# A change to a kernel

A Trainium2 kernel in raw Bass. Each change is traced through the code before it is run; then its result is given, and at the end why.

## The inputs

From the reference program:

~~~python
D_MODEL = 2048
BATCH = 1
SEQ = 512
DEPTH = 1
DEC_BATCH = 1
DEC_SEQ = 32
PAST_LEN = 256
CHUNK = 64
N_META = 16
MIX_WIDTH = D_MODEL
HEAD_DIM = 128
ATTN_WIDTH = MIX_WIDTH // 2
CONV_WIDTH = MIX_WIDTH - ATTN_WIDTH
N_HEADS = ATTN_WIDTH // HEAD_DIM
CONV_GROUP = 128
CONV_K = 3
D_FF = ((8 * D_MODEL // 3 + 255) // 256) * 256
IN_WIDTH = 3 * ATTN_WIDTH + 3 * CONV_WIDTH
SPLITS = [ATTN_WIDTH, 2 * ATTN_WIDTH, 3 * ATTN_WIDTH, 3 * ATTN_WIDTH + CONV_WIDTH, 3 * ATTN_WIDTH + 2 * CONV_WIDTH]
Q_BLOCK = 128
EPS = 1e-6
SB_SCALE = HEAD_DIM ** -0.5
kernel_name = "hymba_stickbreak_shortconv_stream_step"
_drawn_inputs = setup_inputs
def setup_inputs(seed: int = 0) -> dict:
    key = jax.random.key(seed)
    ks = jax.random.split(key, 20)
    f32 = jnp.float32
    def nrm(k, shape, scale):
        return jax.random.normal(k, shape, f32) * scale
    def gain(k, shape):
        return 1.0 + 0.05 * jax.random.normal(k, shape, f32)
    return {
        "x_prompt": nrm(ks[0], (BATCH, SEQ, D_MODEL), 1.0),
        "x_sample": nrm(ks[1], (DEC_BATCH, DEC_SEQ, D_MODEL), 1.0),
        "cache_k": nrm(ks[2], (DEPTH, DEC_BATCH, PAST_LEN, N_HEADS, HEAD_DIM), 1.0),
        "cache_v": nrm(ks[3], (DEPTH, DEC_BATCH, PAST_LEN, N_HEADS, HEAD_DIM), 1.0),
        "state_conv": nrm(ks[4], (DEPTH, DEC_BATCH, CONV_K - 1, CONV_WIDTH), 1.0),
        "meta": nrm(ks[5], (N_META, D_MODEL), 1.0),
        "w_in": nrm(ks[6], (DEPTH, D_MODEL, IN_WIDTH), D_MODEL ** -0.5),
        "w_out": nrm(ks[7], (DEPTH, MIX_WIDTH, D_MODEL), MIX_WIDTH ** -0.5),
        "conv_w": nrm(ks[8], (DEPTH, CONV_K, CONV_WIDTH), CONV_K ** -0.5),
        "g_pre_mix": gain(ks[9], (DEPTH, D_MODEL)),
        "g_post_mix": gain(ks[10], (DEPTH, D_MODEL)),
        "g_attn_out": gain(ks[11], (DEPTH, ATTN_WIDTH)),
        "g_conv_out": gain(ks[12], (DEPTH, CONV_WIDTH)),
        "g_pre_ffn": gain(ks[13], (DEPTH, D_MODEL)),
        "g_post_ffn": gain(ks[14], (DEPTH, D_MODEL)),
        "w_gate": nrm(ks[15], (DEPTH, D_MODEL, D_FF), D_MODEL ** -0.5),
        "w_up": nrm(ks[16], (DEPTH, D_MODEL, D_FF), D_MODEL ** -0.5),
        "w_down": nrm(ks[17], (DEPTH, D_FF, D_MODEL), D_FF ** -0.5),
    }
def setup_inputs(seed=0):
    import zlib
    import numpy as np
    out = dict(_drawn_inputs(seed))
    spreads = {}
    factors = {}
    for name, (base, spread) in spreads.items():
        noise = np.random.default_rng([zlib.crc32(name.encode()), seed]).standard_normal(out[name].shape)
        drawn = base * np.exp(spread * noise) if base else spread * noise
        out[name] = __import__('jax').numpy.asarray(drawn.astype(out[name].dtype))
    for name, factor in factors.items():
        out[name] = (out[name] * factor).astype(out[name].dtype)
    return out
~~~

## The kernel

This version passes the check below. Parts that the changes do not touch are left out, as marked.

~~~python
from contextlib import ExitStack
import concourse.bass as bass
from concourse import mybir
F32 = mybir.dt.float32
F32R = mybir.dt.float32r
ALU = mybir.AluOpType
ACT = mybir.ActivationFunctionType
P = 128
EPS = 1e-6
def build_layer(nc, x_prompt, x_sample, cache_k, cache_v, state_conv, meta, w_in, w_out, conv_w,
                g_pre_mix, g_post_mix, g_attn_out, g_conv_out, g_pre_ffn, g_post_ffn,
                w_gate, w_up, w_down,
# ... lines 13 to 30 left out
    QB = MAIN // P
# ... lines 32 to 72 left out
    with ExitStack() as ctx:
# ... lines 74 to 77 left out
        def sem(name):
            return ctx.enter_context(nc.semaphore(name))
# ... lines 80 to 96 left out
        neg1_r = sb_at("neg1", 211648, [P, P], F32R)
        neg1 = neg1_r[:, :].bitcast(F32)
# ... lines 99 to 132 left out
        m1, u2, m7 = ([sb_at(f"{name}_{odd}", (at, at_odd)[odd], [P, TH]) for odd in range(2)]
# ... lines 134 to 169 left out
        ps = ctx.enter_context(nc.psum_tensor("ps", [P, 8, 512], F32))
        acc = [ps[:, 2 * s:2 * s + 2, 0:HALF] for s in range(2)]
        acc_late = [ps[:, 2 * s:2 * s + 2, 0:LHALF] for s in range(2)]
        def x_bank(c, j):
            n = P if j < QB else TAIL + TS
            return ps[:, 2 + 2 * (c % 3) + j // 3, (j % 3) * P:(j % 3) * P + n]
        bank_a, bank_b, bank_c, bank_d = (ps[:, 4 + j, :] for j in range(4))
        score_banks = [bank_a, bank_b, bank_c]
        x_loaded = [[sem(f"x_loaded{j}_{h}") for h in range(3)] for j in range(QB + 1)]
        cols_loaded = sem("cols_loaded")
        const_ready = sem("const_ready")
        pool_step = sem("pool_step")
# ... lines 182 to 310 left out
        def turned_bank(u, is_y):
            return ps[:, 1 + turn_no(u, is_y) % 7, :]
# ... lines 313 to 399 left out
        def step_bank(step, letter):
            return ps[:, 4 * (step % 2) + "acb".index(letter), 0:TH]
        def quarter(buf, t, n):
            return buf[:, ((1, 2), (0, 3))[t][n], :]
        def down_banks(d, q):
            pair = {"a": 3 * (d % 2), "c": 1, "b": 2}["acababa"[q]]
            return ps[:, 2 * pair:2 * pair + 2, 0:TH]
# ... lines 407 to 409 left out
        def _(sp):
# ... lines 411 to 463 left out
            for p in range(HEADS // 2, (HEADS + GROUPS) // 2):
                load_pair(p, CONV_COLS)
            def load_out(q):
                at_col = q % (KC // 2) * 2 * P
                for k in range(4):
                    load((4, q, T_OUT), k, w_out_v[:, TK * (k % 2):TK * (k % 2 + 1),
                                                   at_col + k // 2 * P:at_col + (k // 2 + 1) * P])
            for q in range(2):
                load_out(q)
            sp.wait_ge(mixed, HEADS + GROUPS)
            sp.wait_ge(conv_stored, 32)
            sp.wait_ge(k_stored, 48 * HEADS)
            for j in range(2):
                sp.wait_ge(v_stored[j], 48 * HEADS // 2)
            for j in range(RING):
                sp.wait_ge(h_stored[j], 16 * (KC // RING))
            for q in range(2, KC):
                load_out(q)
                if q < 6:
                    c0 = 4 * (q - 2)
                    sp.dma_start(resid[:, c0:c0 + 4, :], h_scr[:, c0:c0 + 4, :]).then_inc(h_loaded, 16)
            for k in range(PRE):
                load((4, KC, T_OUT), k, gate_up[k // 2][:, TK * (k % 2):TK * (k % 2 + 1), 0:P])
            def load_panel(step, half):
                _, loaded, _ = panel_of(step, half)
                if step < STEPS:
                    src = gate_up[step % 2][:, KH * half:KH * (half + 1), step // 2 * 2 * P:(step // 2 + 1) * 2 * P]
                else:
                    b, m = (step - STEPS) // NQ, (step - STEPS) % NQ
                    src = w_down_v[:, half, first_pair[b]:first_pair[b + 1], 4 * P * m:4 * P * (m + 1)]
                sp.dma_start(panel_view(step, half), src).then_inc(loaded, 16)
            sp.wait_ge(lo_ready, T_FF)
            load_panel(0, 0)
            load_panel(0, 1)
            def store_hidden(j):
                sp.wait_ge(hid_split, j + 1)
                for part, src in enumerate((hid_hi, hid_lo)):
                    sp.dma_start(ff_scr[part][:, :, j, :], src[:, :, :].bitcast(F32)).then_inc(hid_stored, 16)
            for step in range(1, ALL):
                if step == 1:
                    sp.wait_ge(tile_lo, ring(0, T1) + 1)
                elif step > 2:
                    sp.wait_ge(tile_lo, ring(step - 2, B22) + 1)
                load_panel(step, 0)
                if step == 1:
                    sp.wait_ge(xs_lo, 6)
                    sp.wait_ge(s_made, 4)
                else:
                    sp.wait_ge(tile_lo, ring(step - 1, T1) + 1)
                load_panel(step, 1)
                if step == LAST + 3:
                    store_hidden(FF // 2 - 1)
                if step > 3 and step % 2 == 0 and step // 2 - 2 < FF // 2 - 1:
                    store_hidden(step // 2 - 2)
                if step == ALL - NQ + 1:
                    sp.wait_ge(product_done, 7 * (ALL - NQ))
                    sp.dma_start(h2_back[:, :, :], h_scr[:, :, LATE]).then_inc(h2_back_loaded, 16)
            for u in range(UNITS):
                g, j = u // (QB + 1), u % (QB + 1)
                n, f = rows_of(j), slice(4 * P * g, 4 * P * (g + 1))
                sp.wait_ge(y_made, u + 1)
                out = y_prompt[0][j * P:(j + 1) * P, f] if j < QB else y_sample[0][:, f]
                sp.dma_start(out, y_tok[0:n, j, f]).then_inc(y_stored, 16)
            sp.wait_ge(y_stored, 16 * UNITS)
        @block.tensor
        def _(pe):
            acts = (act_hi, act_lo)
            halves_of_tile = (list(range(TK // 2)), list(range(TK // 2, TK)))
            def chunk(phase, k, no, points, late=False):
                if not known(no) or no >= 2:
                    pe.wait_ge(chunk_copied, no - 1)
                out = (acc_late if late or phase[0] != PAIR_T else acc)[(k // 2) % 2]
                for half in range(2):
                    pe.wait_ge(lo_ready, tile_no(phase, k + half) + 1)
                    for part in range(2):
                        mm = multiply((k + half) % SLOTS, TK, P, 0, *acts, TK * half, out,
                                      halves_of_tile[part], half == 0, half == 1)
                        if part == 0:
                            points[2 * half]()
                    mm.then_inc((first_used, chunk_done)[half], 1)
# ... lines 544 to 549 stand in the diff
                    if c >= 3:
                        pe.wait_ge(h_left, c - 2)
                        pe.wait_ge(h_right, c - 2)
                    if c == 2:
                        pe.wait_ge(cols_ready, 1)
                    for j in range(QB + 1):
                        if c in x_parts:
# ... lines 557 to 563 stand in the diff
                if c >= 3:
                    k = c - 3
                    if k % TK == 0:
                        pe.wait_ge(lo_ready, k // TK + 1)
                    pe.wait_ge(x_ready, k + 1)
                    mm = multiply(k // TK, TK, P, 0, act_hi, act_lo, k // TK * TK, acc[0], [k % TK],
                                  k < TK, k >= TK)
                    if k % TK == TK - 1:
                        mm.then_inc((first_used, chunk_done)[k // TK], 1)
            pe.wait_ge(h_left, KC)
            pe.wait_ge(h_right, KC)
            def input_sums():
                pe.wait_ge(diag_ready, 1)
                for j in range(QB + 1):
                    n = P if j < QB else TAIL + TS
                    mm = nc.tensor.matmul((bank_a, bank_b)[j // 4][:, j % 4 * P:j % 4 * P + n], neg1[0:n, :],
                                          buf_e[0:n, j * P:j * P + n], start=j % 4 == 0, stop=True,
                                          skip_group_check=True)
                mm.then_inc(ms_ready, 1)
            def row_sums(added_up, made, total, square):
                pe.wait_ge(added_up, KC - 1)
                for part, x in enumerate((total, square)):
                    if part:
                        pe.wait_ge(made, KC)
                    for h, bank in enumerate((bank_a, bank_b)):
                        mm = nc.tensor.matmul(bank[:, 0:LHALF], neg1[:, :], x[:, h * LHALF:(h + 1) * LHALF],
                                              start=part == 0, stop=part == 1)
                mm.then_inc(ms_ready, 1)
            def into(out, w, x, start=False):
                return nc.tensor.matmul(out, w, x, start=start, stop=True, skip_group_check=True)
            def scores(a):
                pe.wait_ge(chunk_copied, 3 * a + 3)
                pe.wait_ge(kc_copied, a + 1)
                if known(a) and a == 0:
                    pe.wait_ge(bank_b_clear, 1)
                else:
                    pe.wait_ge(o_copied, a)
                into(bank_a, kT[:, 0:P], qT[:, NMETA:TP], start=True)
                into(bank_b[:, 0:queries_of[1]], kT[:, P:2 * P], qT[:, P:TP], start=True)
                into(bank_c[:, 0:B3 - B2], kT[:, 2 * P:3 * P], qT[:, 2 * P:TP], start=True)
                into(bank_c[:, B3 - B2:ZW - B2], kT[:, 3 * P:4 * P], qT[:, 3 * P:TP])
                for j in range(2):
                    at_b = BC - B1 + j * TS
                    into(bank_b[:, at_b:at_b + TS], kcT[:, j * P:(j + 1) * P], qT[:, TP:T])
                into(bank_b[0:TAIL, BTT - B1:BANK], kT[:, MAIN:TP], qT[:, MAIN:TP])
                into(bank_b[0:TS, BNN - B1:BTT - B1], kT[:, TP:T], qT[:, TP:T]).then_inc(z_ready, 1)
            def exponents(a):
                pe.wait_ge(sp_split, a + 1)
                def wide_sum(out, w, at_z, n):
                    into(out, w, sp_hi[:, at_z:at_z + n])
                    into(out, w, sp_lo[:, at_z:at_z + n])
                wide_sum(bank_a, tri_r, 0, BANK)
                wide_sum(bank_b[:, 0:BNN - B1], tri_r, B1, BNN - B1)
                wide_sum(bank_c[:, 0:ZW - B2], tri_r, B2, ZW - B2)
                into(bank_b[0:TAIL, BTT - B1:BANK], tri[0:TAIL, 0:TAIL], relu[0:TAIL, BTT:B2])
                into(bank_b[0:TS, BNN - B1:BTT - B1], tri[0:TS, 0:TS], relu[0:TS, BNN:BTT])
                def last_queries(i, n):
                    end = key_block_at[i] % BANK + queries_of[i]
                    return score_banks[key_block_at[i] // BANK][:, end - n:end]
                for j in range(1, QB):
                    n = queries_of[j]
                    for i in range(j):
                        if n >= 256:
                            wide_sum(last_queries(i, n), neg1_r[:, :], key_block_at[j], n)
                        else:
                            into(last_queries(i, n), neg1, relu[:, key_block_at[j]:key_block_at[j] + n])
                for i in range(QB):
                    into(last_queries(i, TAIL), neg1[0:TAIL, :], relu[0:TAIL, BTT:B2])
                into(bank_b[:, BC - B1:BC - B1 + TS], neg1, relu[:, BC + TS:BC + 2 * TS])
                new = relu[0:TS, BNN:BTT]
                into(bank_b[:, BC - B1:BNN - B1].rearrange("p (b n) -> p b n", b=2), neg1[0:TS, :],
                     new.unsqueeze(1).broadcast_to([TS, 2, TS])).then_inc(e_ready, 1)
            def attend(a, par, bank_free):
                pe.wait_ge(w_ready, a + 1)
                pe.wait_ge(ends_copied, a + 1)
                pe.wait_ge(vc_loaded, 16 * (a + 1))
                pe.wait_ge(*bank_free)
                v = vtok[:, par]
                for j in range(QB):
                    n = queries_of[j]
# ... lines 644 to 649 left out
            def norm_main(n, *bank_free):
                pe.wait_ge(sq_split, n + 1)
                pe.wait_ge(*bank_free)
                into(bank_d, neg1_r[:, :], sq_hi, start=True)
                into(bank_d, neg1_r[:, :], sq_lo).then_inc(n1_ready, 1)
            def norm_ends(n, bank=None):
# ... lines 656 to 658 left out
                into(bank[:, 256:256 + TS], neg1, buf_e[:, TP:T], start=True)\
# ... lines 660 to 744 left out
            def out_part(e, half, ks):
# ... lines 746 to 748 left out
                for k in ks:
                    c = TK * half + k
                    for w, part in ((hi, 0), (hi, 1), (lo, 0)):
                        x = mx_lo[t][:, (c + 1) % KC, :] if part else mx_hi[t][:, c, :]
                        mm = nc.tensor.matmul(ps[:, n % 4, 0:TH], w[:, k, :], x,
                                              start=c == 0 and w is hi and part == 0,
                                              stop=c == KC - 1 and w is lo, skip_group_check=True)
                if ks[-1] == TK - 1:
                    mm.then_inc((first_used, chunk_done)[half], 1)
            def out_sums(t):
                for part, (x, added_up) in enumerate(((buf_g[:, tokens_of(t)], (sq_added, (KC - 1) * (t + 1))),
# ... lines 760 to 762 left out
                    mm = nc.tensor.matmul(ps[:, 4 + 2 * t, 0:TH], neg1[:, :], x, start=part == 0, stop=part == 1)
# ... lines 764 to 777 left out
            for e in range(2, 2 * KC):
# ... lines 779 to 787 left out
                if e == KC + 9:
                    pe.wait_ge(h2_summed, 4)
                    nc.tensor.matmul(ps[:, 5, 0:TH], neg1[:, :], h2_sq[0][:, 0, :], start=True, stop=True)\
                        .then_inc(ms_ready, 1)
            out_sums(1)
            def pre_product(k):
# ... lines 794 to 798 left out
                for c in range(KH):
                    for w, part in ((hi, 0), (hi, 1), (lo, 0)):
                        mm = nc.tensor.matmul(step_bank(step, "ac"[q]), w[:, c, :], xs[q][:, part, c, :],
                                              start=c == 0 and w is hi and part == 0, stop=c == KH - 1 and w is lo,
                                              skip_group_check=True)
                mm.then_inc(product_done, 1)
            def h2_sums(g):
                pe.wait_ge(h2_squared, 4 + g + 1)
                for c in range(4 * g, 4 * g + 4):
                    mm = nc.tensor.matmul(ps[:, 7, 0:TH], neg1[:, :], h2_sq[1][:, c, :], start=c == 0, stop=c == KC - 1)
                if g == 3:
                    mm.then_inc(ms_ready, 1)
            def keep_busy(n):
                for _ in range(n):
                    nc.tensor.matmul(ps[:, 3, 0:TH], neg1_r[:, :], xs[A11][:, 0, 0, :], start=True, stop=True,
                                     skip_group_check=True)
# ... lines 815 to 828 left out
            def product(out, i, x, begins, ends):
                hi, lo = tile_of(t_hi, i), tile_of(t_lo, i)
                for k in range(KH):
                    for w, part in ((hi, 0), (hi, 1), (lo, 0)):
                        mm = nc.tensor.matmul(out, w[:, k, :], xs[x][:, part, k, :],
                                              start=begins and k == 0 and w is hi and part == 0,
                                              stop=k == KH - 1 and w is lo, skip_group_check=True)
# ... lines 836 to 861 left out
            for d in range(DSTEPS):
                b, m = d // NQ, d % NQ
                for q in range(7):
# ... lines 865 to 885 left out
                    for n in range(2):
                        for k in range(KBS[b]):
                            for w, part in ((hi, 0), (hi, 1), (lo, 0)):
                                mm = nc.tensor.matmul(out[:, n, :], w[:, k, n * P:(n + 1) * P], xd[:, slot, part, k, :],
                                                      start=q in (B11, B21, T3) and k == 0 and w is hi and part == 0,
                                                      stop=k == KBS[b] - 1 and w is lo, skip_group_check=True)
                    mm.then_inc(product_done, 1)
            def token_sums(x, begins=False, ends=False):
                for j in range(QB + 1):
                    n = rows_of(j)
                    mm = nc.tensor.matmul(ps[0:n, 0, j:j + 1], x[:, j * P:j * P + n], neg1[:, 0:1],
                                          start=begins and j == 0, stop=ends, skip_group_check=True)
# ... lines 898 to 931 left out
        def _(act):
# ... lines 933 to 940 left out
                act.dma_start(dst, cache[:, :, bass.ds(i, 1), :].rearrange("p j h d -> p (j h) d"))\
                   .then_inc(done, 16)
            def store_head(prompt, sample, i, src, done):
                act.dma_start(prompt[bass.ds(i, 1), 0:MAIN, :].rearrange("h (j p) d -> p (h j) d", p=P),
                              src[:, 0:QB, :]).then_inc(done, 16)
                act.dma_start(prompt[bass.ds(i, 1), MAIN:TP, :].rearrange("h p d -> p (h d)"),
                              src[0:TAIL, QB, :]).then_inc(done, 16)
                act.dma_start(sample[bass.ds(i, 1), :, :].rearrange("h p d -> p (h d)"),
                              src[0:TS, QB + 1, :]).then_inc(done, 16)
            def make_rstd(r):
                act.wait_ge(ms_ready, r + 1)
                if r:
                    out = rstd[:, tokens_of((r - 1) // 2)]
                    A(out, ps[:, 3 + r, 0:TH], ACT.Ln, scale=-1.0 / D, bias=eps[:, 0:1]).then_inc(ms_log, 1)
                else:
                    out = rstd[:, 0:T]
                    A(out[:, 0:MAIN], bank_a[:, 0:MAIN], ACT.Ln, scale=-1.0 / D, bias=eps[:, 0:1])
                    A(out[:, MAIN:T], bank_b[:, 0:T - MAIN], ACT.Ln, scale=-1.0 / D, bias=eps[:, 0:1])\
                        .then_inc(ms_log, 1)
                act.wait_ge(ms_log, r + 1)
                A(out, out, ACT.Exp, scale=-0.5).then_inc(rstd_ready, 1)
            def load_log_table(r):
                A(sq_sums[:, 1, r:r + 1], eps[:, 0:1], ACT.Ln)
            def norm_log_main(n):
                act.wait_ge(n1_ready, n + 1)
                A(buf_e[:, NMETA:TP], bank_d, ACT.Ln, scale=-1.0 / P, bias=eps[:, 0:1])\
                    .then_inc(n1_log, 1)
            def norm_finish(n, bank=bank_d):
                act.wait_ge(n2_ready, n + 1)
                A(buf_e[:, TP:T], bank[:, 256:256 + TS], ACT.Ln, scale=-1.0 / P, bias=eps[:, 0:1])\
                    .then_inc(n2_log, 1)
                act.wait_ge(n2_log, n + 1)
                A(buf_e[:, LATE], buf_e[:, LATE], ACT.Exp, scale=-0.5).then_inc(norm_ready, 1)
            parts = ((bank_a, 0, 512), (bank_b, 512, 512), (bank_c, B2, ZW - B2))
            def soft_begin(a):
                act.wait_ge(z_ready, a + 1)
                for bank, at_z, n in parts:
                    A(soft[:, at_z:at_z + n], bank[:, 0:n], ACT.Abs)
                for bank, at_z, n in parts:
                    last = A(relu[:, at_z:at_z + n], bank[:, 0:n], ACT.Relu)
                last.then_inc(abs_ready, 1)
            def soft_finish(a):
                act.wait_ge(abs_ready, a + 1)
                A(soft, soft, ACT.Exp, scale=-1.0).then_inc(exp_ready, 1)
                act.wait_ge(exp_ready, a + 1)
                A(soft, soft, ACT.Ln, bias=1.0).then_inc(log_ready, 1)
            def softplus_high(a):
                act.wait_ge(sp_ready, a + 1)
                A(sp_hi, relu, ACT.Copy).then_inc(sp_hi_ready, 1)
            def weights_of(a):
                act.wait_ge(e_ready, a + 1)
                for bank, at_z, n in parts:
                    last = A(soft[:, at_z:at_z + n], bank[:, 0:n], ACT.Exp)
                last.then_inc(w_made, 1)
            def square_mix(src, n, ready):
                act.wait_ge(*ready)
                if not known(n) or n > 0:
                    act.wait_ge(mixed, n)
                A(buf_e[:, LATE], src[:, LATE], ACT.Square).then_inc(sq_ready, 1)
                act.wait_ge(sq_ready, n + 1)
                A(sq_hi, buf_e[:, NMETA:TP], ACT.Copy).then_inc(sq_hi_ready, 1)
            def square_row(src, out, made, added_up, c):
                if not known(c) or c > 1:
                    act.wait_ge(added_up, c - 1)
                if len(src.shape) == 3:
                    out = out.rearrange("p (h t) -> p h t", h=2)
                A(out, src, ACT.Square).then_inc(made, 1)
            for at_col, rows in ((C_STATE, state_conv[0, 0]), (C_CONVW, conv_w[0]),
                                 (C_PREMIX, g_pre_mix), (C_POSTMIX, g_post_mix),
                                 (C_ATTN, g_attn_out), (C_CONV, g_conv_out),
                                 (C_PREFFN, g_pre_ffn), (C_POSTFFN, g_post_ffn)):
                rows = rows.rearrange("a (g p) -> (a g) p", p=P)
                act.dma_start(col_rows[at_col:at_col + rows.shape[0], :], rows).then_inc(cols_loaded, 16)
            def square_x(h, j):
                n = P if j < QB else TAIL + TS
                k = (QB + 1) * h + j
                for part in ((0, 1), (2,))[h]:
                    act.wait_ge(x_loaded[j][part], 32 if j in (0, QB) else 16)
                if k >= 2:
                    act.wait_ge(x_squared, k - 1)
                A(squares_out[0:n, k % 2, :],
                  x_tok[j][0:n, h * D // 2:(h + 1) * D // 2], ACT.Square,
                  accum_out=sq_sums[0:n, h, j:j + 1]).then_inc(x_squared, 1)
            act.wait_ge(const_ready, 4)
            A(rstd[:, 0:1], eps[:, 0:1], ACT.Copy)
            def copy_right(c):
                act.wait_ge(x_turned, c + 1)
                if c >= RING:
                    act.wait_ge(h_stored[c % RING], 16 * (c // RING))
                    act.wait_ge(x_ready, c - RING + 1)
                A(h_ring[:, c % RING, 3 * P:T], ps[:, 3 + 2 * (c % 3), 0:T - 3 * P], ACT.Copy)\
                    .then_inc(h_right, 1)
            copy_right(0)
            round_weights((PAIR_T, 0, 0), 0)
            for c in range(KC):
                s = c % RING
                if c + 1 < KC:
                    copy_right(c + 1)
                if c == 0:
                    act.wait_ge(cols_ready, 1)
                act.wait_ge(h_left, c + 1)
                act.wait_ge(h_right, c + 1)
                A(act_hi[:, c, :], h_ring[:, s, :], ACT.Copy, scale=cols[:, C_PREMIX + c:C_PREMIX + c + 1])\
                    .then_inc(x_hi_ready, 1)
                if c % 2:
                    square_x(c // 2 // (QB + 1), c // 2 % (QB + 1))
                if c in (6, 12):
                    round_weights((PAIR_T, 0, 0), c // 6)
            for j in range(KC // 2 - QB - 1, QB + 1):
                square_x(1, j)
            def head(p, u, i, has_attention, has_norm):
                a, n = i - 1, i - 2
                for s in range(6):
                    if s == 1 and has_attention:
                        soft_finish(a)
                        if has_norm:
                            norm_finish(n)
                    round_weights((PAIR_T, p, 0), 6 * u + s + LEAD)
                    if s == 0:
                        if has_attention:
                            act.wait_ge(kc_turned, i)
                        else:
                            act.wait_ge(x_squared, 2 * (QB + 1))
                            for j in range(RING):
                                act.wait_ge(h_stored[j], 16 * (KC // RING))
                        load_cache(kc_v, i, kc_tok, kc_loaded)
                        if has_norm:
                            norm_log_main(n)
                        if has_attention:
                            soft_begin(a)
                    if s == 1:
                        if not has_attention:
                            make_rstd(0)
                        if has_attention:
                            softplus_high(a)
                            act.wait_ge(ends_copied, a + 1)
                            store_head(kp, ks, a, ktok, k_stored)
                            store_head(vp, vs, a, vtok[:, (u + 1) % 2], v_stored[(u + 1) % 2])
                    if s == 3 and has_attention:
                        weights_of(a)
                    if s == 4:
                        if has_attention:
                            square_mix(buf_g[:, :], a, (o_copied, a + 1))
                            act.wait_ge(o_ready, i)
                        load_cache(vc_v, i, vc, vc_loaded)
            def group(p, u, i, first_pair=False):
                last = HEADS - 1
                for s in range(6):
                    if s == 1 and first_pair and u == 0:
                        soft_finish(last)
                        norm_finish(last - 1)
                    round_weights((PAIR_T, p, 0), 6 * u + s + LEAD)
                    if first_pair and u == 0:
                        if s == 0:
                            norm_log_main(last - 1)
                            soft_begin(last)
                        if s == 1:
                            softplus_high(last)
                            act.wait_ge(ends_copied, HEADS)
                            store_head(kp, ks, last, ktok, k_stored)
                            store_head(vp, vs, last, vtok[:, last % 2], v_stored[last % 2])
                        if s == 3:
                            weights_of(last)
                        if s == 4:
                            square_mix(buf_g[:, :], last, (o_copied, HEADS))
                        continue
                    if first_pair and s == 0:
# ... lines 1108 to 1164 left out
            for e in range(2 * KC):
# ... lines 1166 to 1177 left out
                A(squares[n % 2][:, t * TH:(t + 1) * TH], ps[:, n % 4, 0:TH], ACT.Square).then_inc(sq_made, 1)
# ... lines 1179 to 1331 left out
            A(rstd_tok, ps[:, 0, 0:QB + 1], ACT.Ln, scale=-1.0 / D, bias=eps[:, 0:1]).then_inc(ms_log, 1)
# ... lines 1333 to 1337 left out
        def _(dve):
# ... lines 1339 to 1408 left out
            V.memset(sq_sums[:, :, :], 0.0).then_inc(const_ready, 1)
            def copy_left(c):
# ... lines 1411 to 1413 left out
                V.tensor_copy(h_ring[:, c % RING, 0:3 * P], ps[:, 2 + 2 * (c % 3), 0:3 * P])\
# ... lines 1415 to 1582 left out
            for e in range(2 * KC):
# ... lines 1584 to 1591 left out
                V.tensor_scalar(wide_c[:, n, tokens_of(t)], ps[:, n % 4, 0:TH], column(n + C_POSTMIX), None, ALU.mult)\
# ... lines 1593 to 1743 left out
                combine(step + 1, T1)
                c22(step)
                combine(step + 1, T2)
                if step:
                    tile_rest(ring(step + 1, B21))
                c21(step)
                combine(step + 1, T3)
                tile_rest(ring(step + 1, T2))
            def take_down(d, q):
                t, n, before = {B11: (0, 0, None), B21: (0, 0, B11), T2: (1, 0, None), T3: (1, 1, None),
                                T1: (1, 1, T3), T4: (1, 0, T2), B22: (0, 1, None)}[q]
                c = 4 * (d % NQ) + 2 * n
                y = y_parts[c // KH][:, c % KH:c % KH + 2, t * TH:(t + 1) * TH]
                dve.wait_ge(product_done, 7 * (STEPS + d) + q + 1)
                if d == KH // 4 and q == B11:
                    dve.wait_ge(hid_stored, 32 * (FF // 2))
                if before is not None:
                    dve.wait_ge(y_added, 7 * d + before + 1)
                elif d >= NQ:
                    dve.wait_ge(y_added, 7 * (d - NQ) + 7)
                if before is None and d < NQ:
                    V.tensor_copy(y, down_banks(d, q)).then_inc(y_added, 1)
                else:
                    V.tensor_tensor(y, down_banks(d, q), y, ALU.add).then_inc(y_added, 1)
            for d in range(DSTEPS):
                step = STEPS + d
                more = step + 1 < ALL
                if d:
                    take_down(d - 1, B22)
                if d == DSTEPS - 1:
                    dve.wait_ge(y_added, 7 * d)
                    V.memset(ps[:, 0, 0:QB + 1], 0.0).then_inc(sums_clear, 1)
                tile_rest(ring(step, T3))
                combine(step, T4)
                if d == 0:
                    times_gate(LAST)
                take_down(d, B11)
                tile_rest(ring(step, T1))
                take_down(d, B21)
                tile_rest(ring(step, T4))
                if d == 1:
                    hidden_rest(FF // 2 - 1)
                take_down(d, T2)
                tile_rest(ring(step, B22))
                if d == 0:
                    times_gate_rest(LAST)
                    hidden_sums(FF // 2 - 1)
                take_down(d, T3)
                if d == 0:
                    more_hidden_sums(FF // 2 - 1)
                if more:
                    tile_rest(ring(step + 1, B11))
                    combine(step + 1, T1)
                take_down(d, T1)
                if more:
                    combine(step + 1, T2)
                    tile_rest(ring(step + 1, B21))
                take_down(d, T4)
                if more:
                    combine(step + 1, T3)
                    tile_rest(ring(step + 1, T2))
            take_down(DSTEPS - 1, B22)
            dve.wait_ge(last_squared, 2)
            V.tensor_tensor(y_sq_last[:, 3, :], y_sq_last[:, 2, :], y_sq_last[:, 3, :], ALU.add).then_inc(last_added, 1)
            dve.wait_ge(rstd_ready, 6)
            for u in range(UNITS):
                g, j = u // (QB + 1), u % (QB + 1)
                n, f = rows_of(j), slice(4 * P * g, 4 * P * (g + 1))
                dve.wait_ge(h_copied, u + 1)
                dve.wait_ge(y_turned, u + 1)
                V.scalar_tensor_tensor(out=y_tok[0:n, j, f], in0=turned_bank(u, 1)[0:n, :], scalar=rstd_tok[0:n, j:j + 1],
                                       in1=y_tok[0:n, j, f], op0=ALU.mult, op1=ALU.add).then_inc(y_made, 1)
        def add_square(pool, total, square, made, added_up, c):
            pool.wait_ge(made, c + 1)
            if c == 0:
                ins = nc.gpsimd.tensor_copy(total, square)
            else:
                pool.wait_ge(added_up, c)
                ins = nc.gpsimd.tensor_tensor(total, total, square, ALU.add)
            ins.then_inc(added_up, 1)
        @block.gpsimd
        def _(pool):
            G = nc.gpsimd
            G.memset(neg1, -1.0).then_inc(const_ready, 1)
            G.memset(ident[:, :], 0.0).then_inc(pool_step, 1)
            pool.wait_ge(pool_step, 1)
            G.affine_select(out=ident[:, :], in_=ident[:, :], compare_op=ALU.not_equal, fill=1.0, base=0,
                            pattern=[[-1, P]], channel_multiplier=1).then_inc(const_ready, 1)
            pool.wait_ge(const_ready, 3)
            G.affine_select(out=tri_r[:, :], in_=neg1, compare_op=ALU.is_ge, fill=0.0, base=0,
                            pattern=[[-1, P]], channel_multiplier=1).then_inc(const_ready, 1)
            for k in range(1, LEAD):
                pool.wait_ge(lo_ready, k)
                rest_of_weights((PAIR_T, 0, 0), k, nc.gpsimd)
            def mask(buf, made, ready, heads):
                pool.wait_ge(x_squared, 2 * (QB + 1))
                pool.wait_ge(made, heads)
                for at_z, n, first in ((0, P, NMETA), (B1, P, 0), (B3, P, 0), (B2, P, 0), (BTT, TAIL, 0),
                                       (BNN, TS, 0)):
                    x = buf[0:n, at_z:at_z + n]
                    last = G.affine_select(out=x, in_=x, compare_op=ALU.is_gt, fill=0.0, base=first,
                                           pattern=[[1, n]], channel_multiplier=-1)
                last.then_inc(ready, 1)
            for heads in range(1, HEADS + 1):
                mask(relu, sp_made, sp_ready, heads)
                mask(soft, w_made, w_ready, heads)
            for c in range(TK):
                pool.wait_ge(mix_hi, c + 1)
                G.tensor_tensor(mx_lo[0][:, c + 1, :], wide_c[:, c, tokens_of(0)], mx_hi[0][:, c, :].bitcast(F32),
                                ALU.subtract).then_inc(mix_split[0], 1)
            for t in range(2):
                for c in range(KC - 1):
                    total, square = buf_g[:, tokens_of(t)], squares[c % 2][:, t * TH:(t + 1) * TH]
                    pool.wait_ge(sq_made, KC * t + c + 1)
                    if c == 0:
                        ins = G.tensor_copy(total, square)
                    else:
                        pool.wait_ge(sq_added, (KC - 1) * t + c)
                        ins = G.tensor_tensor(total, total, square, ALU.add)
                    ins.then_inc(sq_added, 1)
            for c in range(LASTC):
                add_square(pool, y_sq_sum[:, :], y_sq[c % 2][:, :], y_squared, y_sq_added, c)
_INS = ["x_prompt", "x_sample", "cache_k", "cache_v", "state_conv", "meta", "w_in", "w_out", "conv_w",
        "g_pre_mix", "g_post_mix", "g_attn_out", "g_conv_out", "g_pre_ffn", "g_post_ffn",
        "w_gate", "w_up", "w_down"]
def kernel(**inputs):
    import numpy as _np
    import concourse.bacc as _bacc
    from concourse import mybir as _mybir
    from concourse.bass_utils import run_bass_kernel_spmd as _run
    arrays = {f"in_{n}_dram": _np.ascontiguousarray(inputs[n]) for n in _INS}
    nc = _bacc.Bacc("TRN2", target_bir_lowering=False, num_devices=1)
    args = [nc.dram_tensor(n, a.shape, _mybir.dt.from_np(a.dtype), kind="ExternalInput").ap()
            for n, a in arrays.items()]
    _, seq, d = inputs["x_prompt"].shape
    _, ts, _ = inputs["x_sample"].shape
    tp = inputs["meta"].shape[0] + seq
    depth, _, _, heads, hd = inputs["cache_k"].shape
    state = inputs["state_conv"].shape
    outs = [(1, seq, d), (1, ts, d), (depth, 1, tp, heads, hd), (depth, 1, tp, heads, hd), state,
            (depth, 1, ts, heads, hd), (depth, 1, ts, heads, hd), state]
    for i, shape in enumerate(outs):
        args.append(nc.dram_tensor(f"out_{i}_dram", shape, _mybir.dt.float32, kind="ExternalOutput").ap())
    args.append(nc.dram_tensor("h_scratch", (128, d // 128, tp + ts), _mybir.dt.float32, kind="Internal").ap())
    build_layer(nc, *args)
    r = _run(nc, [arrays], core_ids=[0])
    return tuple(r.results[0][f"out_{i}_dram"] for i in range(len(outs)))
~~~

## The check

Each version is built for the chip and then run in the instruction-level simulator with its race detector on. The run must end, and the outputs must be finite and agree with the reference within bounds. A version can fail by a data race, a semaphore race, a deadlock, NaN or inf, wrong values, a read of memory that it has not written, or a refusal by the build. The simulator fills memory that was never written with NaN and refuses most reads of bytes that still belong to an earlier tile.

## Change 1, to the kernel above

~~~diff
--- before.py
+++ after.py
@@ -544,6 +544,12 @@
                     points[2 * half + 1]()
             def turn(out, src, n):
                 return nc.tensor.transpose(out, src, ident[0:n, 0:n])
+            def keep_busy_first(n):
+                for _ in range(n):
+                    nc.tensor.matmul(ps[:, 0, 0:P], neg1_r[:, :], neg1_r[:, :], start=True, stop=True,
+                                     skip_group_check=True)
+            pe.wait_ge(const_ready, 2)
+            keep_busy_first(28)
             pe.wait_ge(const_ready, 4)
             for c in range(KC + 3):
                 if c < KC:
@@ -557,7 +563,11 @@
                             pe.wait_ge(x_loaded[j][x_parts.index(c)], 32 if j in (0, QB) else 16)
                         n = P if j < QB else TAIL + TS
                         mm = turn(x_bank(c, j), x_tok[j][0:n, c * P:(c + 1) * P], n)
+                        if c == 0 and j < QB:
+                            keep_busy_first(6)
                     mm.then_inc(x_turned, 1)
+                    if c < 3:
+                        keep_busy_first(6)
                 if c == 1:
                     pe.wait_ge(cols_loaded, 16 * 8)
                     turn(bank_d[:, 0:NCOL], col_rows, NCOL).then_inc(cols_turned, 1)
~~~

### Trace

1. The diff, hunk by hunk.
   - Hunk 1 defines `keep_busy_first(n)`: matmuls of `neg1_r` by `neg1_r` into `ps[:, 0, 0:P]` (bank 0, 128 columns).
   - It adds `pe.wait_ge(const_ready, 2)` and 28 such matmuls ahead of the existing `pe.wait_ge(const_ready, 4)`.
   - Hunk 2 adds six matmuls after each transpose with `c == 0 and j < QB`, and six more after `x_turned` is incremented for c = 0, 1, 2.

2. Operands. `neg1_r` is `sb_at("neg1", 211648, [P, P], F32R)`, 512 bytes per partition. Both operands are F32R, 128 by 128, and start at partition 0. The output is 128 fp32 columns, 512 bytes of a 2 KiB bank. Existing code already uses `neg1_r[:, :]` as the stationary operand against F32R data, and the kernel memsets these bytes through the F32 view `neg1`. The operands' shapes and memories are legal for TensorE. No new space is taken.

3. Does bank 0 hold anything that these writes could spoil? With QB = 512/128 = 4, `x_bank(c, j)` uses bank `2 + 2 * (c % 3) + j // 3`. That is banks 2 and 3 for c = 0, 4 and 5 for c = 1, and 6 and 7 for c = 2. `bank_d` is bank 7. Bank 0 belongs to `acc[0]`, whose first use in this loop is `multiply(...)` at `if c >= 3:`, with k = 0 and beginning argument `k < TK`. The last keep-busy group runs in the c = 2 trip, before c = 3, on the same engine. The Trainium skill's PSUM page says matmuls start and complete in program order, so their writes land in that order. The body of `multiply` is left out; its beginning argument is true at k = 0. No printed early reader touches bank 0: `copy_left` reads bank 2 + 2*(c%3), and `copy_right` reads bank 3 + 2*(c%3).

4. Do the inserted matmuls disturb a transpose or its increment? At c = 0 they follow j = 0, 1, 2, 3 but not j = 4. The loop assigns `mm = turn(...)` each trip, and the helper returns nothing to `mm`, so `mm.then_inc(x_turned, 1)` still hangs on the j = 4 transpose. `x_turned` still gets one increment per c. Bank 0's zero region is separate from banks 2 to 7, so the `start=True` clears cannot affect transpose banks. This closes.

5. Can any of this hang? `const_ready` at 2 requires nothing from TensorE: the printed Pool increments before its own wait are `G.memset(neg1, -1.0)` and the `affine_select` of `ident`, and `pool_step` is raised by Pool itself. The transposes keep their `x_loaded` waits. No new cycle appears.

6. Which increments meet the new wait? The printed ones on `const_ready` are four:
   - Pool: `G.memset(neg1, -1.0).then_inc(const_ready, 1)`.
   - Pool, after `pool.wait_ge(pool_step, 1)`: the `affine_select` into `ident`.
   - VectorE: `V.memset(sq_sums[:, :, :], 0.0).then_inc(const_ready, 1)`.
   - Pool, after `pool.wait_ge(const_ready, 3)`: the `affine_select` into `tri_r`.
   The earlier VectorE lines are left out, but the totals 3 and 4 in the older waits fit exactly these four.

7. Are the older waits unambiguous? Pool's wait for 3 needs neg1, ident and sq_sums, because tri is issued only after it. The waits for 4 on TensorE and ScalarE need all four. Each names one set of increments, whatever the speed of the engines.

8. Is the wait for 2 equally unambiguous? Three increments can arrive before tri: neg1 and ident from Pool, and sq_sums from VectorE. Nothing printed orders the VectorE memset against either Pool instruction. If VectorE is quick, the value 2 is neg1 plus sq_sums. If it is slow, the value 2 is neg1 plus ident. So different increments can satisfy the same wait, on two unsynchronised engines.

9. Does the ambiguity expose `neg1` itself? With Pool completing neg1 before ident, any two of the three include neg1, so its bytes would be present and the values right. The ident increment also sits behind `pool_step`. The count therefore gives usable data by arithmetic, and a wrong value is not the likely symptom. The wait nevertheless does not identify its producers: the VectorE increment can stand in for the ident one. That is the semaphore race the check lists, and the later wait for 4 comes after the 28 matmuls, too late to settle it.

10. Weighing. Bank 0, the transposes and the progress of the engines hold. The fault met first is `pe.wait_ge(const_ready, 2)`, whose value can be formed by neg1 with ident or by neg1 with sq_sums. The ambiguity stands in the code, although every such pair contains neg1; a detector that judges only the data order would let it pass. The forecast is a reported semaphore race on `const_ready`.

Verdict before the run: it fails with a semaphore race (chance of passing: 32 in 100).

### Result

The version failed with a semaphore race.

~~~text
SemaphoreRace: Pool (I-28079) increments semaphore 116:const_ready from 2 to 3 and is not ordered after PE (I-911)'s wait for it >= 2, which can be met by DVE (I-24208) (incremented it to 2) and also by this update: on hardware the wait may pass after either.
~~~

## Trying a fix

Step 8 found it. `pe.wait_ge(const_ready, 2)` is PE (I-911); DVE (I-24208), the `sq_sums` memset, raised the count to 2, and Pool (I-28079), the `ident` `affine_select`, raised it from 2 to 3. Waiting for 3 names one set of increments, as Pool's own wait does.

~~~diff
--- before.py
+++ after.py
@@ -549,5 +549,5 @@
                     nc.tensor.matmul(ps[:, 0, 0:P], neg1_r[:, :], neg1_r[:, :], start=True, stop=True,
                                      skip_group_check=True)
-            pe.wait_ge(const_ready, 2)
+            pe.wait_ge(const_ready, 3)
             keep_busy_first(28)
             pe.wait_ge(const_ready, 4)
~~~

The count 3 needs `neg1`, `ident` and `sq_sums`. Only the `tri_r` increment remains, and Pool issues it after waiting for those same three, so it is ordered after every increment that the new wait counts. No deadlock arises: the older wait for 4 already needed them. What remains is a fault the race may have hidden, such as a left-out user of bank 0 or something in the inserted matmuls; neither shows in the printed lines. Chance of passing: 90 in 100.

The patched version passed the check.

The run confirms that the wait for 3 raises no race or deadlock and that the outputs agree; the patched version was not run on a chip. The patch cures the fault but adds more order than needed: the 28 matmuls read only `neg1`, yet now wait for `ident` and the `sq_sums` memset as well, and of the four increments only that of `tri_r` is not waited for. Naming that memset as the VectorE producer leans on left-out lines. No other printed wait needs mending.

## Why change 1 failed

The rule that decides the case, and that the check's message applies: where a wait for at least a count can be met by different increments, one that it did not count must be ordered after the wait or after those it counted. Before the change, the wait for 3 stood ahead of tri on Pool, and the waits for 4 took the full set.

A chip would probably not be harmed (not run): `neg1` comes first on Pool's queue, and the matmuls' products in bank 0 are scratch.

The trace in hindsight. Steps 7 and 8 decided it and hold: step 8 found that the wait for 2 does not name its increments, and step 7's account of Pool's wait for 3 supplied the repair. Step 6 took the total of four from the printed increments and the older waits, with earlier VectorE lines left out; the patched version's pass fits it. Step 3 rested on the unprinted body of `multiply` for overwriting bank 0; the patched version keeps the same matmuls and passes, which settles that doubt for the simulator. Step 10's reserve, that a detector might judge only the data order, is settled: the check objects to the ambiguous count even where `neg1` is written.

To carry over. When a wait for a partial count is added on a semaphore that several engines increment, list every increment that can arrive before or after the wait's value is reached; if different unordered increments can make up the count, give the needed producer its own semaphore, or wait for a count whose remaining increments are each ordered after the wait or after the ones it counts.
